# A change to a kernel

A Trainium2 kernel in raw Bass. Each change is traced through the code before it is run; then its result is given, and at the end why.

## The inputs

From the reference program:

~~~python
D_MODEL = 1024
BATCH = 1
SEQ = 256
DEPTH = 2
D_FF = 2816
RWKV_HEADS = 8
RWKV_HEAD_DIM = 64
RWKV_WIDTH = RWKV_HEADS * RWKV_HEAD_DIM
RWKV_DECAY_RANK = 32
RWKV_A_RANK = 32
RWKV_GATE_RANK = 96
MLSTM_HEADS = 4
MLSTM_HEAD_DIM = 128
MLSTM_WIDTH = MLSTM_HEADS * MLSTM_HEAD_DIM
MLSTM_CONV = 4
MLSTM_CHUNK = 128
RWKV_COLS = 3 * RWKV_WIDTH + RWKV_DECAY_RANK + RWKV_A_RANK + RWKV_GATE_RANK
MLSTM_COLS = 4 * MLSTM_WIDTH + 2 * MLSTM_HEADS
GATE_COLS = 2 * D_MODEL
N_IN = RWKV_COLS + MLSTM_COLS + GATE_COLS
RMS_EPS = 1e-6
RWKV_GN_EPS = 64e-5
MLSTM_NORM_EPS = 1e-5
L2_EPS = 1e-12
kernel_name = 'hybrid_rwkv7_mlstm_macaron_adaln'
~~~

The reference program's inputs, by name, type and shape:

~~~text
x: float32 [1, 256, 1024]
c: float32 [1, 1024]
ada_w: float32 [2, 1024, 9216]
ada_b: float32 [2, 9216]
norm_g: float32 [2, 3, 1024]
ffn_w_in: float32 [2, 2, 1024, 5632]
ffn_w_out: float32 [2, 2, 2816, 1024]
mix_w_in: float32 [2, 1024, 5800]
rwkv_mu: float32 [2, 1696]
rwkv_w0: float32 [2, 512]
rwkv_w_up: float32 [2, 32, 512]
rwkv_a0: float32 [2, 512]
rwkv_a_up: float32 [2, 32, 512]
rwkv_g_up: float32 [2, 96, 512]
rwkv_k_k: float32 [2, 512]
rwkv_k_a: float32 [2, 512]
rwkv_r_k: float32 [2, 8, 64]
rwkv_ln_g: float32 [2, 512]
rwkv_ln_b: float32 [2, 512]
mlstm_conv_w: float32 [2, 4, 1024]
mlstm_conv_b: float32 [2, 1024]
mlstm_gate_b: float32 [2, 8]
mlstm_ln_g: float32 [2, 512]
branch_w_rwkv: float32 [2, 512, 1024]
branch_w_mlstm: float32 [2, 512, 1024]
mix_w_out: float32 [2, 1024, 1024]
final_g: float32 [1024]
~~~

## The kernel

This version passes the check below. Parts that the changes do not touch are left out, as marked.

~~~python
from contextlib import ExitStack
import numpy as np
import concourse.bass as bass
from concourse import mybir
F32 = mybir.dt.float32
ALU = mybir.AluOpType
ACT = mybir.ActivationFunctionType
AXX = mybir.AxisListType.X
P = 128
D = 1024
KT = D // P
T = 256
TT = T // P
# ... lines 14 to 19 left out
SLOT = 3 * D
FULLS = 8
END_BANKS = (1, 2, 3, 7)
RW = 512
# ... lines 24 to 30 left out
C_IF = C_O + 512
C_GR = C_IF + 8
C_GM = C_GR + D
PROJ = [
    [(0, 256, 0), (512, 128, 256)],
    [(C_WA, 64, 0), (C_IF, 4, 64), (C_IF + 4, 4, 96), (C_G, 96, 128), (640, 128, 224)],
    [(768, 256, 0), (256, 128, 256)],
    [(384, 128, 0), (1024, 256, 128)],
    [(1280, 256, 0), (C_Q, 128, 256)],
    [(C_Q + 128, 384, 0)],
    [(C_K, 384, 0)],
    [(C_K + 384, 128, 0), (C_V, 256, 128)],
    [(C_V + 256, 256, 0), (C_O, 128, 256)],
    [(C_O + 128, 384, 0)],
]
WIDE = [max(at + w for _, w, at in block) for block in PROJ]
N_PROJ = len(PROJ)
U_GATES = NC + N_PROJ
U_BRANCH = U_GATES + KT
U_OUT = U_BRANCH + 4
# ... lines 51 to 57 stand in the diff
    last, places, held, had = [-1] * RING_CELLS, [], [], []
    def oldest(size, withheld):
        starts = [c for c in range(0, RING_CELLS, size) if not set(range(c, c + size)) & withheld]
        return min(starts, key=lambda c: max(last[c:c + size]))
    withheld = set()
    for u in range(DEPTH * USES):
        if u % USES == HELD_FROM:
            c = oldest(3, set())
            held.append(c)
            had.append(max(last[c:c + 3]))
            withheld = set(range(c, c + 3))
        if u % USES == HELD_TO:
            withheld = set()
        size = CELLS[u % USES]
        c = oldest(size, withheld)
        places.append((c, max(last[c:c + size])))
# ... lines 74 to 76 left out
PAIRS = (("k 1", 2, 0, (2, 0), (2, 128)), ("q 1", 0, 1, (5, 128), (5, 256)), ("mk 0", 2, 0, (6, 0), (6, 128)),
         ("mk 1", 0, 1, (6, 256), (7, 0)),
# ... lines 79 to 82 left out
    i, at = PAIR_NAMES.index(label), 2 if buffers else 1
# ... lines 84 to 120 left out
    before, done = 0.0, []
# ... lines 122 to 136 left out
class Steps:
    def __init__(self, name, numbers, sem):
        self.name, self.sem = name, sem
        self.known = numbers.get(name)
        self.numbers = numbers
        self.count = 0
        self.layer = None
        self.labels = {}
    def step(self, label=None, layer=None):
        self.count += 1
        if label is not None:
            key = (self.layer if layer is None else layer, label)
            assert key not in self.labels, key
            self.labels[key] = self.count
        return self.sem, 1
    def close(self):
        self.numbers[self.name] = self.labels
    def at(self, l, label):
        if self.known is None:
            return self.sem, 1
        return self.sem, self.known[(l, label)]
    def last(self, l=None):
        return self.sem, self.count
def trunk(nc, numbers, x_in, c_in, ada_w, ada_b, norm_g, ffn_w_in, ffn_w_out, mix_w_in, rwkv_mu, rwkv_w0,
          rwkv_w_up, rwkv_a0, rwkv_a_up, rwkv_g_up, rwkv_k_k, rwkv_k_a, rwkv_r_k, rwkv_ln_g, rwkv_ln_b,
          conv_w, conv_b, gate_b, mlstm_ln_g, branch_r, branch_m, w_out, final_g, out):
    with ExitStack() as ctx:
        def sb(name, shape):
            return ctx.enter_context(nc.sbuf_tensor(name, shape, F32))
        def sem(name):
            return ctx.enter_context(nc.semaphore(name))
        def view(flat, *shape):
            names = "abcd"[:len(shape)]
            return flat.rearrange("p (" + " ".join(names) + ") -> p " + " ".join(names),
                                  **dict(zip(names, shape)))
        x = sb("x", [P, KT, T])
        xn = sb("xn", [P, TT, D])
        hT = sb("hT", [P, KT, T])
# ... lines 175 to 181 left out
        gate_c = sb("gate_c", [P, KT])
        shift_c = sb("shift_c", [P, KT])
        scale_c = sb("scale_c", [P, KT])
        cond = sb("cond", [P, KT])
        final_c = sb("final_c", [P, KT])
        ahead_c = sb("ahead_c", [P, 3])
        rs = sb("rs", [P, T])
        rstd = sb("rstd", [P, TT])
# ... lines 190 to 196 left out
        up_g = sb("up_g", [96, RW])
# ... lines 198 to 212 left out
        low_g = sb("low_g", [96, T])
# ... lines 214 to 239 left out
        def group_set(flat):
            return (view(flat[:, 0:1024], 2, TT, 2, P), view(flat[:, 1024:1536], 2, T),
# ... lines 242 to 244 left out
        v_tm = carve(4, TT, P)
        b_tm = carve(4, TT, P)
        region = taken[0]
        k_tm = carve(4, TT, P)
# ... lines 249 to 259 left out
        v_aug = carve(TT, NH, 129)
# ... lines 261 to 266 left out
        mrb = carve(16, 64)
        o64 = carve(16, 32)
        mk = carve(16, P)
# ... lines 270 to 274 left out
        uz = carve(16, P)
        h_s = carve(12, 64)
        qt = view(set_0[:, 1024:2048], 8, P)
# ... lines 278 to 280 left out
        y_squares = view(mrb.rearrange("p a b -> p (a b)"), 2, 8, 64)
# ... lines 282 to 284 left out
        final_diag = view(raw[:, :, :].rearrange("p a b -> p (a b)")[:, 0:D], KT, P)
        scaled = view(arena[:, 0:KT * (T + 1)], KT, T + 1)
        quarters = view(xn[:, :, :].rearrange("p a b -> p (a b)"), 2, 4, 2, P)
        in_sums = view(ada_stage[:, :, :, :].rearrange("p a b c -> p (a b c)"), 2, 4, 4, P)
        in_t_sums = [view(flat, 4, P) for flat in (ada_acc[:, 0, :], ada_acc[:, 1, :], ada_turn[:, :], arena[:, 15616:16128])]
        in_parts = view(xn[:, 1, 0:5 * P], 5, P)
        gate_parts = view(xn[:, 0, 0:4 * P], 4, P)
        shift_tmp = view(xn[:, 0, 0:512], 2, T)
        y_tmp = layer_sets[0][0][2]
        branch_gates = view(ada_stage[:, :, :, :].rearrange("p a b c -> p (a b c)"), KT, 2, T)
        merged = view(xn[:, :, :].rearrange("p a b -> p (a b)"), KT, T)
        yn_r = xn[:, :, 0:512]
        yn_m = xn[:, :, 512:1024]
        ps = ctx.enter_context(nc.psum_tensor("ps", [P, 8, 512], F32))
        def quad(b):
            return view(ps[:, b, :], 4, P)
        def duo(b):
            return view(ps[:, b, :], 2, T)
        slot_full = [sem(f"slot_full{s}") for s in range(FULLS)]
        slot_free = sem("slot_free")
        ada_full = [sem(f"ada_full{s}") for s in range(2)]
        first_full = [sem(f"first_full{s}") for s in range(6)]
        half_full = sem("half_full")
        ada_done = sem("ada_done")
        c_full = sem("c_full")
        x_full = sem("x_full")
        g_full = sem("g_full")
        params_full = sem("params_full")
        stored = sem("stored")
        gu_ready = sem("gu_ready")
        sil_ready = sem("sil_ready")
        hid_ready = sem("hid_ready")
        w_summed = sem("w_summed")
        t_summed = sem("t_summed")
        h_summed = sem("h_summed")
        x_products = sem("x_products")
        z_products = sem("z_products")
        x_copied = sem("x_copied")
        z_copied = sem("z_copied")
        parts_ready = sem("parts_ready")
        PE = Steps("pe_done", numbers, sem("pe_done"))
        DV = Steps("dve_done", numbers, sem("dve_done"))
        AC = Steps("act_done", numbers, sem("act_done"))
        PO = Steps("pool_done", numbers, sem("pool_done"))
        def slot(l, use, size=SLOT):
            at = 1024 * RING[l * USES + use][0]
            return ring[:, at:at + size]
        def full_of(l, use):
            return slot_full[(l * USES + use) % FULLS]
        def t_sums_done(l, name):
            return 4 * (1 + [(None, "start"), (0, "mixer"), (0, "half 1"), (1, "mixer")].index((l, name)))
        def landed(l, use):
            u = l * USES + use
            return full_of(l, use), 16 * sum(FILL[n % USES] for n in range(u % FULLS, u + 1, FULLS))
        def tile_weights(l, place):
            b, at = place
            return view(slot(l, NC + b, 8 * WIDE[b]), 8, WIDE[b])[:, :, at:at + P]
        def pair_weights(l, label):
            _, _, _, top, bottom = PAIRS[PAIR_NAMES.index(label)]
            if bottom is None:
                w = view(slot(l, U_GATES + top, 2048), 2, 8, P)
                return w[:, 0], w[:, 1]
            return tile_weights(l, top), tile_weights(l, bottom)
        def gate_blocks(l, ct):
            flat = slot(l, U_GATES + ct)
# ... lines 350 to 364 left out
            return (2 * l + half) * (PAIRS_FF - 1) + p - 1
        def up_weights(l, half, p):
            return view(slot(l, up_use(half, p), 4096), 8, 2, 2 * P)
        def down_weights(l, half, p):
            return view(slot(l, down_use(half, p), 2048), 2, 2, 4, P)
        def steps_before(l, half):
            return (2 * l + half) * STEPS
        def first_rows(col, n):
            return ada_w[0, n * 512:n * 512 + 512, col:col + BLOCK].rearrange("(k p) n -> p k n", p=P)
        def unit_rows(l, col, n):
            return ada_w[l, n * 256:n * 256 + 256, col:col + WIDE_BLOCK].rearrange("(k p) n -> p k n", p=P)
        def wide_stage(v):
            return view(ada_stage[:, v % 2].rearrange("p a b -> p (a b)"), 2, WIDE_BLOCK)
        def t_hid_done(l, half, p):
            batch = next(n for n, (_, end) in enumerate(T_BATCHES) if p < end)
            return 4 * ((2 * l + half) * len(T_BATCHES) + batch + 1)
        block = ctx.enter_context(nc.Block())
        @block.sync
        def _(sp):
            waited = [0]
            def room(l, use):
                u, before = l * USES + use, RING[l * USES + use][1]
                if before >= 0:
                    sp.wait_ge(slot_free, before + 1)
                waited[0] = max(waited[0], before + 1)
                assert u < FULLS or waited[0] >= u - FULLS + 1, u
            def ffn(l, half):
                win = ffn_w_in[l:l + 1, half, :, :].rearrange("a (k p) (g n) -> p (a k) g n", p=P, g=2)
                for p in range(PAIRS_FF):
                    use, col = up_use(half, p), 2 * P * p
                    room(l, use)
                    rows = slice(KT // 2 if l == half == p == 0 else 0, KT)
                    for g in range(2):
                        sp.dma_start(up_weights(l, half, p)[:, rows, g, :], win[:, rows, g, col:col + 2 * P])\
                          .then_inc(full_of(l, use), 16)
                for p in range(PAIRS_FF):
                    use, row = down_use(half, p), 2 * P * p
                    room(l, use)
                    sp.dma_start(view(slot(l, use, 2048), 2, D),
                                 ffn_w_out[l:l + 1, half, row:row + 2 * P, :].rearrange("a (c p) n -> p (a c) n", p=P))\
                      .then_inc(full_of(l, use), 16)
            sp.dma_start(rows_c[:, :], c_in.rearrange("a (k p) -> (a k) p", p=P)).then_inc(c_full, 16)
            sp.dma_start(xn[:, :, :], x_in.rearrange("b (t p) d -> p (b t) d", p=P)).then_inc(x_full, 16)
            for u in (4, 5, 2, 3, 6, 7):
                sp.dma_start(ada_first[:, u - 2], first_rows(u // 2 * BLOCK, u % 2))\
                  .then_inc(first_full[u - 2], 16)
                if u == 5:
                    win = ffn_w_in[0:1, 0, :, :].rearrange("a (k p) (g n) -> p (a k) g n", p=P, g=2)
                    for g in range(2):
                        sp.dma_start(up_weights(0, 0, 0)[:, 0:KT // 2, g, :], win[:, 0:KT // 2, g, 0:2 * P])\
                          .then_inc(half_full, 16)
            for l in range(DEPTH):
                ll = bass.ds(l, 1)
                ffn(l, 0)
                win = mix_w_in[ll, :, :].rearrange("a (k p) n -> p (a k) n", p=P)
                for b, pieces in enumerate(PROJ):
                    use = NC + b
                    room(l, use)
                    dst = view(slot(l, use, 8 * WIDE[b]), 8, WIDE[b])
# ... lines 424 to 444 stand in the diff
                    sp.dma_start(view(slot(l, use, 2048), 8, 256),
                                 w_out[ll, :, n * 256:n * 256 + 256].rearrange("a (k p) n -> p (a k) n", p=P))\
                      .then_inc(full_of(l, use), 16)
                ffn(l, 1)
            for t in range(TT):
                for n in range(2):
                    sp.wait_ge(*(AC if n else DV).at("end", f"out {t} {n}"))
                    sp.dma_start(out[0, t * P:t * P + P, n * 512:n * 512 + 512], xn[:, t, n * 512:n * 512 + 512])\
                      .then_inc(stored, 16)
            sp.wait_ge(stored, TT * 2 * 16)
        @block.gpsimd
        def _(po):
            def fill(tile, value, label=None):
                if PO.last(None)[1]:
                    po.wait_ge(*PO.last(None))
# ... lines 460 to 469 left out
            for n, value in enumerate((RMS_EPS, GN_EPS, ML_EPS, float(np.log(2.0 ** 8)))):
# ... lines 471 to 496 left out
            def of_chunks(tile):
                for c in range(2):
                    po.wait_ge(*PO.last(None))
                    rows = slice(64 * c, 64 * c + 64)
                    po.tensor_copy(tile[rows, :], full[rows, rows]).then_inc(*PO.step())
            def of_blocks(tile):
                for r in range(4):
                    po.wait_ge(*PO.last(None))
                    rows = slice(32 * r, 32 * r + 32)
                    po.tensor_copy(tile[rows, :], full[rows, rows]).then_inc(*PO.step())
            full = y_r[:, 0, 0:P]
            for n, first in enumerate((0, 1, 0)):
                fill(full, 1.0)
                keep(full, ALU.is_ge, -first, [[1, P]], -1, 0.0)
                diagonal_blocks(full, 64)
                of_chunks(mask_t[:, n, :])
            for n, size in enumerate((16, 32)):
                fill(full, 1.0)
                keep(full, ALU.is_ge, -1, [[-1, P]], 1, 0.0)
                diagonal_blocks(full, size)
# ... lines 517 to 520 left out
            for l in range(DEPTH):
                for half in range(2):
# ... lines 523 to 526 left out
                    for n, (layer, col) in enumerate(ada_blocks(l, half)):
                        for h in range(UNITS):
                            v = ADA_BEFORE[l, half] * UNITS + n * UNITS + h
                            po.wait_ge(ada_done, 4 * (v + 1) if v < 2 else 16 + 2 * (v - 1))
                            if v == 0:
                                po.wait_ge(*landed(0, up_use(0, 1)))
                            if half and n == 0:
                                po.wait_ge(*DV.at(l, "merge 3"))
                            po.dma_start(wide_stage(v), unit_rows(layer, col, h)).then_inc(ada_full[v % 2], 16)
            PO.close()
        @block.scalar
        def _(ac):
            def act(out_, in_, func, label=None, **kw):
                nc.scalar.activation(out_, in_, func, **kw).then_inc(*AC.step(label))
            def scaled_ahead(l, name):
                for k in range(KT):
# ... lines 543 to 562 left out
            def ffn(l, half, before):
                nc.scalar.preload_act_table(ACT.Silu)
                for s in range(STEPS):
# ... lines 566 to 573 left out
                    if s == 0 and before[1] != "start":
# ... lines 575 to 577 left out
                        continue
                    if s == 1 and before[1] != "start":
# ... lines 580 to 582 left out
                        continue
                    if s < 2:
                        ac.wait_ge(gu_ready, n + 1)
                        nc.scalar.activation(sil[:, s, :], ps[:, 4 + s, 0:256], ACT.Silu).then_inc(sil_ready, 1)
                        continue
                    i, (bank_x, _, bank_z), part = pairs_before(l, half, p), up_banks(p), parts[p % 2]
                    ac.wait_ge(x_products, 3 * i + 1)
                    nc.scalar.activation(part[:, 0, :], ps[:, bank_x, 0:256], ACT.Copy).then_inc(x_copied, 1)
# ... lines 591 to 593 left out
                    nc.scalar.activation(part[:, 1, :], ps[:, bank_x, 0:256], ACT.Copy).then_inc(x_copied, 1)
                    ac.wait_ge(z_products, 2 * i + 1)
                    nc.scalar.activation(part[:, 2, :], ps[:, bank_z, 0:256], ACT.Copy).then_inc(z_copied, 1)
                    ac.wait_ge(x_products, 3 * i + 3)
                    nc.scalar.activation(part[:, 3, :], ps[:, bank_x, 0:256], ACT.Copy).then_inc(x_copied, 1)
# ... lines 599 to 604 left out
            def params_of(l, first=0, end=N_PARAM_DMAS):
                def rows(src):
                    return src.rearrange("a (r p) -> (a r) p", p=P)
                ll = slice(l, l + 1)
                params = (
                    (rows_a[R_ADA:R_ADA + 72, :], rows(ada_b[ll, :])),
                    (rows_a[R_NORM:R_NORM + 24, :], norm_g[ll, :, :].rearrange("a n (r p) -> (a n r) p", p=P)),
                    (rows_b[RB_MU:RB_MU + 12, :], rows(rwkv_mu[ll, 0:C_WA])),
                    (rows_b[RB_MUWA:RB_MUWA + 1, 0:64], rwkv_mu[ll, C_WA:C_G]),
                    (rows_b[RB_MUG:RB_MUG + 1, 0:96], rwkv_mu[ll, C_G:C_Q]),
                    (rows_b[RB_W0:RB_W0 + 4, :], rows(rwkv_w0[ll, :])),
                    (rows_b[RB_A0:RB_A0 + 4, :], rows(rwkv_a0[ll, :])),
                    (rows_b[RB_KK:RB_KK + 4, :], rows(rwkv_k_k[ll, :])),
                    (rows_b[RB_KA:RB_KA + 4, :], rows(rwkv_k_a[ll, :])),
                    (rows_b[RB_RK:RB_RK + 4, :], rwkv_r_k[ll, :, :].rearrange("a (r h) n -> (a r) (h n)", h=2)),
                    (rows_b[RB_LNG:RB_LNG + 4, :], rows(rwkv_ln_g[ll, :])),
                    (rows_b[RB_LNB:RB_LNB + 4, :], rows(rwkv_ln_b[ll, :])),
                    (rows_b[RB_CW:RB_CW + 32, :], conv_w[ll, :, :].rearrange("a w (r p) -> (a w r) p", p=P)),
                    (rows_b[RB_CB:RB_CB + 8, :], rows(conv_b[ll, :])),
                    (rows_b[RB_MLG:RB_MLG + 4, :], rows(mlstm_ln_g[ll, :])),
                    (rows_b[RB_BI:RB_BI + 1, 64:68], gate_b[ll, 0:4]),
                    (rows_b[RB_BI:RB_BI + 1, 96:100], gate_b[ll, 4:8]),
                    (up_wa[0:32, :], rwkv_w_up[ll, :, :].rearrange("a r n -> (a r) n")),
                    (up_wa[32:64, :], rwkv_a_up[ll, :, :].rearrange("a r n -> (a r) n")),
                    (up_g[:, :], rwkv_g_up[ll, :, :].rearrange("a r n -> (a r) n")),
# ... lines 630 to 633 left out
            for t in range(TT):
# ... lines 635 to 648 left out
            for l in range(DEPTH):
# ... lines 650 to 655 left out
                def raw_tiles(first, bank, label):
                    ac.wait_ge(*PE.at(l, label))
                    act(raw[:, first:first + 2, 1:T + 1], duo(bank), ACT.Copy, label)
                def conv_tiles(first, bank, label):
                    ac.wait_ge(*PE.at(l, label))
                    act(conv_in[:, first:first + 2, 3:T + 3], duo(bank), ACT.Copy, label)
# ... lines 662 to 673 left out
                def sigmoids(g):
                    ac.wait_ge(*PE.at(l, f"up w {g}"))
                    ac.wait_ge(*PE.at(l, f"up {g}"))
                    for n, (dst, rows) in enumerate(((sw, RB_W0), (aa, RB_A0))):
                        for q in range(2):
                            p = 2 * g + q
                            act(dst[:, q, :], duo(6 + n)[:, q, :], ACT.Sigmoid, f"sigmoids {g}" if n and q else None,
# ... lines 681 to 698 left out
                ac.wait_ge(*PE.at(l, "low rank"))
                act(raw_wa[:, 1:T + 1], ps[0:100, 1, 0:256], ACT.Identity, "low rank w",
                    bias=par_b[0:100, RB_BI:RB_BI + 1])
                act(raw_g[:, 1:T + 1], ps[0:96, 1, 256:512], ACT.Copy, "low rank")
                ac.wait_ge(*PE.at(l, "k 0"))
                act(raw[:, 5, 1:T + 1], duo(0)[:, 1, :], ACT.Copy, "k 0")
# ... lines 705 to 721 left out
                ac.wait_ge(*DV.at(l, "low rank shifted"))
                act(low_wa[0:32, :], low_wa[0:32, :], ACT.Tanh, "tanh")
                act(low_g[:, :], low_g[:, :], ACT.Sigmoid, "low g")
# ... lines 725 to 734 left out
                first_of("mk 0")
                first_of("mk 1")
# ... lines 737 to 741 left out
                act(sig_o[:, 0:2, :], duo(0), ACT.Sigmoid, "o 0")
# ... lines 743 to 746 left out
                for b in range(2):
                    ac.wait_ge(*PE.at(l, f"state {b}"))
                    act(c_aug[:, 2 * b:2 * b + 2, :], duo(4 + b)[:, :, 0:129], ACT.Copy, f"state {b}")
                ac.wait_ge(*PE.at(l, "o 1"))
                act(sig_o[:, 2:4, :], duo(1), ACT.Sigmoid, "o 1")
# ... lines 752 to 758 left out
                def turned(name):
                    ac.wait_ge(*PE.at(l, f"turned {name}"))
                    dst = {"v": v_tm, "b": b_tm, "k": k_tm}[name].rearrange("p q t c -> p (q t) c")
# ... lines 762 to 801 left out
                for n, bank in ((0, 3), (1, 2)):
                    ac.wait_ge(*PE.at(l, f"uz {n}"))
                    act(uz[:, 8 * n:8 * n + 8:2, :], quad(bank), ACT.Copy, f"uz {n}")
# ... lines 805 to 834 left out
            act(rstd[:, :], ps[:, 0, 0:TT], ACT.Sqrt, "root", scale=1.0 / D, bias=eps[:, 0:1])
            ac.wait_ge(*DV.at("end", "rstd"))
            for t in range(TT):
# ... lines 838 to 841 left out
        def _(dv):
# ... lines 843 to 882 left out
            def modulated(l, name):
# ... lines 884 to 886 left out
                for b in range(1, 4):
                    two, k = slice(2 * b, 2 * b + 2), 2 * b + 1
# ... lines 889 to 894 left out
            def squares(l, name):
                for b in range(2):
                    two = slice(2 * b, 2 * b + 2)
# ... lines 898 to 908 left out
            def residual_part(l, name, b, bank=None):
                bank = b if bank is None else bank
                dv.wait_ge(*PE.at(l, f"Y {name} {b}"))
                for k in (2 * b, 2 * b + 1):
                    free(V.scalar_tensor_tensor(x[:, k, :], duo(bank)[:, k % 2, :], gate_c[:, k:k + 1], x[:, k, :],
                                                ALU.mult, ALU.add), f"x {name} {b}" if k % 2 else None)
            def ffn_up(l, half, before):
                for s in range(STEPS):
                    n, p = steps_before(l, half) + s, s - 1
                    if s < 2:
# ... lines 919 to 939 left out
                        continue
                    dst = hidT[:, 2 * p:2 * p + 2, :]
                    i, (bank_x, bank_w, bank_z), part = pairs_before(l, half, p), up_banks(p), parts[p % 2]
                    dv.wait_ge(x_copied, 3 * i + 3)
                    dv.wait_ge(z_copied, i + 1)
                    free(V.tensor_tensor(part[:, 0, :], part[:, 0, :], ps[:, bank_w, 0:256], ALU.add))
                    free(V.tensor_tensor(part[:, 2, :], part[:, 2, :], part[:, 3, :], ALU.add))
                    dv.wait_ge(z_products, 2 * i + 2)
                    V.tensor_tensor(part[:, 1, :], part[:, 1, :], ps[:, bank_z, 0:256], ALU.add).then_inc(parts_ready, 1)
# ... lines 949 to 956 left out
                    free(V.tensor_tensor(dst[:, :, 0:P], part[:, 0, :].rearrange("p (c n) -> p c n", c=2),
                                         ps[:, bank_x, 0:256].rearrange("p (c n) -> p c n", c=2), ALU.mult))
                    V.tensor_tensor(dst[:, :, P:T], part[:, 1, :].rearrange("p (c n) -> p c n", c=2),
                                    part[:, 2, :].rearrange("p (c n) -> p c n", c=2), ALU.mult).then_inc(hid_ready, 1)
# ... lines 961 to 963 left out
            def ffn_down(l, half):
# ... lines 965 to 984 left out
                else:
                    link(l, V.tensor_tensor(mod[:, 64:72], ps[:, 7, 0:8], par_a[:, R_ADA + 64:R_ADA + 72], ALU.add))
                    factors(l, "half 1", 64, None, 0.5, None)
                    if l + 1 == DEPTH:
                        dv.wait_ge(*PE.at(l, "final column"))
                        link(l, V.tensor_copy(final_c[:, :], ps[:, 7, 128:136]))
                        free(V.tensor_tensor(final_diag, ident[:, :].unsqueeze(1).broadcast_to([P, KT, P]),
                                             final_c[:, :].unsqueeze(2).broadcast_to([P, KT, P]),
# ... lines 993 to 1038 left out
            def weight_sums(l, half, p, late):
# ... lines 1040 to 1045 left out
                if not late:
                    dv.wait_ge(*landed(l, up_use(half, p)))
# ... lines 1048 to 1054 left out
            def down_sums(l, half, p):
# ... lines 1056 to 1059 left out
                dv.wait_ge(*landed(l, down_use(half, p)))
# ... lines 1061 to 1132 left out
            for u, stage, full in ((0, ada_stage[:, 0], ada_full[0]), (1, ada_stage[:, 1], ada_full[1]),
                                   (2, ada_first[:, 0], first_full[0]), (3, ada_first[:, 1], first_full[1])):
                acc = ada_acc[:, u // 2, :]
                dv.wait_ge(full, 16)
# ... lines 1137 to 1164 left out
            for l in range(DEPTH):
# ... lines 1166 to 1211 left out
                def pair_sums(label):
# ... lines 1213 to 1215 left out
                    for use in pair_uses(label):
                        dv.wait_ge(*landed(l, use))
# ... lines 1218 to 1226 left out
                def gate_sums_first(ct):
                    a11, a12, a21, a22, s1, s2 = gate_blocks(l, ct)
                    dv.wait_ge(*landed(l, U_GATES + ct))
# ... lines 1230 to 1345 left out
                dv.wait_ge(*AC.at(l, "low rank"))
# ... lines 1347 to 1438 left out
                def power(label):
                    dv.wait_ge(*PE.at(l, label))
                    for g in (1, 0):
                        part = px[:, 1, 8 * g:8 * g + 8]
# ... lines 1443 to 1498 left out
                dv.wait_ge(*PE.at(l, "mrb"))
# ... lines 1500 to 1503 left out
                for n, bank in ((0, 1), (1, 0)):
                    dv.wait_ge(*PE.at(l, f"uz {n}"))
# ... lines 1506 to 1513 left out
                dv.wait_ge(*PE.at(l, "qt"))
# ... lines 1515 to 1546 left out
                def out_weight_sums(p):
# ... lines 1548 to 1551 left out
                    dv.wait_ge(*landed(l, use))
# ... lines 1553 to 1557 left out
                for j in range(4):
                    part = branch_gates[:, 2 * j:2 * j + 2, 1, :]
# ... lines 1560 to 1563 left out
                for j in range(4):
                    two = slice(2 * j, 2 * j + 2)
                    part = branch_gates[:, two, 0, :]
# ... lines 1567 to 1618 left out
        def _(pe):
            def mm(out_, lhsT, rhs, start=True, stop=True, **kw):
                return nc.tensor.matmul(out_, lhsT, rhs, start=start, stop=stop, **kw)
# ... lines 1622 to 1630 left out
            def ahead(l, name, w0, w1, w2):
                pe.wait_ge(*DV.at(l, f"factors {name}"))
                for n, w in enumerate((w0, w1, w2)):
                    for k in range(KT):
# ... lines 1635 to 1641 left out
                        last = mm(ps[:, (4, 7, 5)[n], 0:T + 1], w(k), scaled[:, k, :], start=(k == 0),
                                  stop=(k == KT - 1))
# ... lines 1644 to 1648 left out
            def ada_columns(bank, at, first, blocks, label, start=True):
                red = ada_red[:, first:first + blocks, :].rearrange("p a (b c) -> p (a b) c", c=4)
                for b in range(4):
                    last = mm(ps[32 * b:32 * b + 32, bank, at:at + 4 * blocks], spread[:, :], red[:, :, b],
                              start=start, skip_group_check=not start)
# ... lines 1654 to 1660 left out
            def ffn(l, half, name, before):
# ... lines 1662 to 1667 left out
                def up(s):
                    w = up_weights(l, half, 0)
                    if s == 0:
                        pe.wait_ge(*landed(l, up_use(half, 0)))
# ... lines 1672 to 1676 left out
                    for g in range(first, 2):
                        for k in range(0 if first else KT // 2, KT):
                            if s == g == first:
                                hT_ready(*before, k)
                            last = mm(duo(3 if first else 4 + s)[:, g, :], w[:, k, g, s * P:s * P + P], hT[:, k, :], start=(k == 0),
                                      stop=(k == KT - 1), skip_group_check=not first)
                    last.then_inc(gu_ready, 1)
                def up_pair(p):
# ... lines 1685 to 1691 left out
                    pe.wait_ge(*landed(l, up_use(half, p)))
                    if p > 1:
                        pe.wait_ge(hid_ready, n0 + p)
                    def product(bank, a, b, first=False, final=False):
                        for c in range(2):
                            for j in range(4):
                                last = mm(ps[:, bank, c * P:c * P + P], a[:, j, c * P:c * P + P], b(j),
                                          start=(first and c == j == 0), stop=(final and j == 3), skip_group_check=True)
# ... lines 1700 to 1728 left out
                def down_product(number, p):
# ... lines 1730 to 1736 left out
                    if number == 1:
                        pe.wait_ge(*landed(l, down_use(half, p)))
# ... lines 1739 to 1741 left out
                    for i in range(4):
                        last = mm(quad(bank)[:, i, :], a[:, i, :], b, start=(p == i == 0),
                                  stop=(p == PAIRS_FF - 1), skip_group_check=True)
# ... lines 1745 to 1779 left out
            for t in range(TT):
                for k in range(KT):
# ... lines 1782 to 1793 left out
            def row_columns(n, at):
                pe.wait_ge(*AC.at(None, f"row {n}"))
                for i in range(4):
                    last = mm(ps[:, 3, at + i:at + i + 1], xn[0:1, n, i * P:i * P + P], ident[0:1, 0:1],
                              start=(i == 0), skip_group_check=True)
                return last
            def first_halves(s, halves=(0, 1)):
                w = up_weights(0, 0, 0)
                for g in halves:
                    for k in range(KT // 2):
                        if s == g == 0:
                            hT_ready(None, "start", k)
                        mm(duo(4 + s)[:, g, :], w[:, k, g, s * P:s * P + P], hT[:, k, :], start=(g == k == 0),
                           stop=False, skip_group_check=True)
            pe.wait_ge(*AC.at(None, "cond"))
            pe.wait_ge(*AC.at(None, "x 1 1"))
            ada_row(0, 0, KT).then_inc(*PE.step("row 0"))
# ... lines 1811 to 1825 left out
            for l in range(DEPTH):
# ... lines 1827 to 1830 left out
                def block_of(b):
                    use = NC + b
                    pe.wait_ge(*landed(l, use))
                    return view(slot(l, use, 8 * WIDE[b]), 8, WIDE[b])
                def product(out_, w, cols, tokens=None, after=False):
                    for k in range(KT):
                        if after:
                            hT_ready(l, "half 0", k)
                        if tokens is None:
                            last = mm(out_, w[:, k, cols], hT[:, k, :], start=(k == 0), stop=(k == KT - 1))
                        else:
                            last = mm(out_, hT[:, k, tokens], w[:, k, cols], start=(k == 0), stop=(k == KT - 1))
# ... lines 1843 to 1846 left out
                def tile(bank, n, w, at, rows=P, label=None, after=False):
                    last = product(ps[0:rows, bank, n * 256:n * 256 + 256], w, slice(at, at + rows), after=after)
                    if label is not None:
                        last.then_inc(*PE.step(label))
                def pair(label, begin=True, end=True):
                    _, bank, buffer, _, _ = PAIRS[PAIR_NAMES.index(label)]
                    for use in pair_uses(label):
                        pe.wait_ge(*landed(l, use))
# ... lines 1855 to 1882 left out
                def gates(place):
                    x11, x12, x21, x22 = (lambda j, k=k, t=t: hT[:, k + j, t:t + P] for k in (0, 4) for t in (0, P))
                    t1, t2, t3, t4 = (lambda j, t=t: t[:, j, :] for t in in_t_sums)
                    both = view(ps[:, 6:8, :].rearrange("p a b -> p (a b)"), 8, P)
                    for ct, n in gate_sevenths(place):
                        a11, s4, s3, a22, s1, s2 = gate_blocks(l, ct)
                        a12 = s4
                        if n == 0:
                            pe.wait_ge(*landed(l, U_GATES + ct))
                            pe.wait_ge(*DV.at(l, f"gates {ct - 1} bank read" if ct > 2 else "num read"))
                        elif n == 3:
                            pe.wait_ge(*DV.at(l, f"s3 gates {ct}"))
                        elif n == 4:
                            pe.wait_ge(*DV.at(l, f"s2 gates {ct}"))
                            if ct > 2:
                                pe.wait_ge(*DV.at(l, f"gates {ct - 1}"))
                        elif n == 6:
                            pe.wait_ge(*DV.at(l, f"s4 gates {ct}"))
                        at, w, x_ = ((0, a11, x11), (1, a12, x21), (3, a22, t4), (2, s3, t3), (4, s2, t2), (5, s1, t1),
                                     (6, s4, x22))[n]
                        for j in range(4):
                            last = mm(both[:, at, :], w[:, j, :], x_(j), start=(j == 0), stop=(j == 3))
                            if j == 0 and owed[0]:
                                last.then_inc(slot_free, 1)
                                owed[0] = False
                        if n == 1:
                            last.then_inc(*PE.step(f"gates {ct} a12"))
                        elif n == 3:
                            last.then_inc(*PE.step(f"gates {ct} bank"))
                        elif n == 6:
                            last.then_inc(*PE.step(f"gates {ct}"))
                            owed[0] = True
                def r_up(g):
                    for q in range(2):
                        p = 2 * g + q
                        for n, rows in enumerate((slice(0, 32), slice(32, 64))):
                            last = mm(duo(6 + n)[:, q, :], up_wa[rows, p * P:p * P + P], low_wa[rows, :])
# ... lines 1920 to 1940 left out
                tile(1, 1, w, 128, rows=96, label="low rank")
                tile(0, 1, w, 224, label="k 0")
                owed[0] = True
                pe.wait_ge(*AC.at(l, "low rank w"))
                pe.wait_ge(*DV.at(l, "proj 0"))
                for bank, rows in ((5, slice(64, 68)), (4, slice(96, 100))):
# ... lines 1947 to 1954 left out
                pe.wait_ge(*DV.at(l, "low rank shifted"))
# ... lines 1956 to 1959 left out
                pe.wait_ge(*AC.at(l, "low rank"))
# ... lines 1961 to 1984 left out
                pair("mk 0")
# ... lines 1986 to 1988 left out
                pair("mk 1")
                owed[0] = True
                w = block_of(7)
                pe.wait_ge(*DV.at(l, "mk 0"))
                def values(half, at, *tiles):
                    for t in tiles:
                        last = product(ps[:, 2 + t, half * 256:half * 256 + 256], w, slice(at, at + 256),
                                       slice(t * P, t * P + P))
# ... lines 1997 to 2004 left out
                for h in range(NH):
                    rows = slice(32 * h, 32 * h + 32)
# ... lines 2007 to 2010 left out
                for n, (row, c) in enumerate(((c_, 0), (c_, 1), (en, 0), (en, 1), (wi, 0))):
# ... lines 2012 to 2014 left out
                pe.wait_ge(*DV.at(l, "mk 1"))
# ... lines 2016 to 2035 left out
                for h in range(NH):
                    if h % 2 == 0:
                        pe.wait_ge(*DV.at(l, f"weights {h // 2}"))
                    last = mm(duo(4 + h // 2)[:, h % 2, 0:129], wk[:, h, :], v_aug[:, 0, h, :])
# ... lines 2040 to 2059 left out
                chunks = [slice(64 * c, 64 * c + 64) for c in range(2)]
                def turned_heads():
                    pe.wait_ge(*DV.at(l, "m normed"))
                    for h in range(NH):
                        for c in range(2):
                            last = turn(duo(4 + h // 2)[:, h % 2, c * P:c * P + P], yn_m[:, c, h * P:h * P + P])
                        if h % 2:
                            last.then_inc(*PE.step(f"y_m {h // 2}"))
                heads = [(q, t, h, slice(64 * h, 64 * h + 64)) for q in range(4) for t in range(TT) for h in range(2)]
                quarter = [slice(32 * r, 32 * r + 32) for r in range(4)]
                def home(c, h):
                    return chunks[(c + h) % 2]
                def turned(name):
                    source = {"v": lambda q, t: raw[:, 8 + q, 1 + t * P:1 + t * P + P],
                              "b": lambda q, t: sets[q // 2][3][:, 0, q % 2, t * P:t * P + P],
                              "k": lambda q, t: sets[q // 2][3][:, 1, q % 2, t * P:t * P + P]}[name]
                    for q in range(4):
                        for t in range(TT):
                            at = 64 * (2 * q + t)
                            for h, hh in enumerate(chunks):
                                last = nc.tensor.transpose(ps[:, h, at:at + 64], source(q, t)[hh], ident[hh, hh])
# ... lines 2081 to 2095 left out
                for q, t, h, hh in heads:
                    ar, bt, kt, hats = sets[q // 2]
                    at = 64 * (2 * q + t)
                    for r, rows in enumerate(quarter):
                        begin = t * P + 64 * (r // 2)
                        last = mm(ps[rows, h, at + 32 * (1 - r % 2):at + 64], ar[hh, q % 2, t, 0, rows],
                                  bt[hh, q % 2, begin:begin + 32 + 32 * (r % 2)])
                last.then_inc(*PE.step("n"))
                gates("n")
                def products_mk(g):
                    ar, bt, kt, hats = sets[g]
                    for q, t, h, hh in heads[0:8]:
                        at = P * (2 * q + t)
                        for c in range(2):
                            last = mm(ps[home(c, h), 4 + h, at:at + P], kt[hh, q, t * P + 64 * c:t * P + 64 * c + 64],
                                      ar[hh, q, t, :, chunks[c]])
# ... lines 2112 to 2146 left out
                for q in range(4):
                    for t in range(TT):
# ... lines 2149 to 2159 left out
                for q, t, h, hh in heads:
                    i, at = 4 * q + 2 * t + h, 64 * (2 * q + t)
                    for c in range(2):
                        last = mm(ps[chunks[c], 4 + h, at:at + 64], mk[home(c, h), i, 0:64], v_tm[home(c, h), q, t, hh])
# ... lines 2164 to 2168 left out
                for q, t, h, hh in heads:
                    ar, bt, kt, hats = sets[q // 2]
                    at = 64 * (2 * q + t)
                    for c in range(2):
                        last = mm(ps[home(c, h), 4 + h, at:at + 64], bt[hh, q % 2, t * P + 64 * c:t * P + 64 * c + 64],
                                  ar[hh, q % 2, t, 1, chunks[c]])
                last.then_inc(*PE.step("mrb"))
# ... lines 2176 to 2179 left out
                for n, banks in enumerate(((3, 1), (2, 0))):
                    for e in range(4 * n, 4 * n + 4):
                        at = e % 4 * P
                        for h in range(2):
                            for c in range(2):
                                last = mm(ps[home(c, h), banks[h], at:at + P], xf[chunks[c], 2 * e + h, :],
                                          az[chunks[c], 2 * e + h, :])
                    last.then_inc(*PE.step(f"uz {n}"))
                gates("i")
                pe.wait_ge(*AC.at(l, "uz 1"))
                pe.wait_ge(*DV.at(l, "uz 1"))
                def chunks_of(t, first, end):
                    return range(max(2 * t, first), min(2 * t + 2, end))
                for q, t, h, hh in heads:
                    for c in chunks_of(t, 1, 3):
                        last = mm(ps[hh, 1 + c, 64 * q:64 * q + 64], uz[home(c, h), 4 * q + 2 * t + h, 0:64],
                                  b_tm[home(c, h), q, t, hh])
                last.then_inc(*PE.step("gt"))
                for q in range(4):
                    for t in range(TT):
                        for n in range(2):
                            for h, hh in enumerate(chunks):
                                for c in chunks_of(t, 0, 3):
                                    at, rows = 64 * (q + 4 * (c // 2)), home(c, h)
                                    dst = ps[hh, c % 2, at:at + 64]
                                    if n == 0:
                                        mm(dst, b_tm[rows, q, t, hh], uz[rows, 4 * q + 2 * t + h, 64:128], stop=False)
# ... lines 2207 to 2217 stand in the diff
                    return ps[:, 4 + h, (4 * t + q) * 64:(4 * t + q) * 64 + 64]
                def chain_step(c):
                    for q in range(4):
                        for h in range(2):
                            hh = slice(64 * h, 64 * h + 64)
                            at = 256 * (c - 1) + 64 * q
                            last = mm(ps[hh, 2, at:at + 64], gt_s[hh, 2 * q + c - 1, :], state(q, c)[hh, :])
                    last.then_inc(*PE.step(f"chain {c}"))
                gates("j")
# ... lines 2227 to 2248 stand in the diff
                        cc = chunks[c % 2]
# ... lines 2250 to 2260 stand in the diff
                            last = turn(duo(2 + b)[:, p % 2, t * P:t * P + P], yn_r[:, t, p * P:p * P + P])
                    last.then_inc(*PE.step(f"y turned {b}"))
                def branch(n, j, y, label):
                    use = U_BRANCH + 2 * n + j // 2
                    if j % 2 == 0:
                        pe.wait_ge(*landed(l, use))
                    w = view(slot(l, use, 2048), 4, 512)
                    for i in range(2):
                        at = (2 * j + i) % 4 * P
                        for k in range(4):
                            last = mm(duo(4 + j)[:, i, :], w[:, k, at:at + P], y[:, k, :], start=(k == 0),
                                      stop=(k == 3))
                            if i == k == 0 and owed[0]:
                                last.then_inc(slot_free, 1)
                                owed[0] = False
# ... lines 2276 to 2290 left out
                def out_pair(p):
                    w = view(slot(l, U_OUT + p, 2048), 8, 2, P)
# ... lines 2293 to 2306 left out
                for p in range(3):
                    both, a11, a12, a22, s1, s2, s3, s4 = out_pair(p)
                    pe.wait_ge(*landed(l, U_OUT + p))
# ... lines 2310 to 2333 left out
                w = view(slot(l, U_OUT + 3, 2048), 8, 256)
                pe.wait_ge(*landed(l, U_OUT + 3))
                for i in range(2):
                    for k in range(KT):
                        last = mm(duo(6)[:, i, :], w[:, k, i * P:i * P + P], merged[:, k, :], start=(k == 0),
                                  stop=(k == KT - 1))
# ... lines 2340 to 2348 left out
            for b in range(4):
                pe.wait_ge(*DV.at(DEPTH - 1, f"x half 1 {b}"))
                if b == 3:
                    pe.wait_ge(*DV.at(DEPTH - 1, "end squares"))
                    for n in range(2):
                        for t in range(TT):
                            last = mm(ps[:, 0, t:t + 1], hT[:, n, t * P:t * P + P], ones[:, 0:1],
                                      start=(n == t == 0), stop=(n == 1), skip_group_check=True)
                    last.then_inc(*PE.step("sum"))
                for k in (2 * b, 2 * b + 1):
                    for t in range(TT):
# ... lines 2360 to 2380 left out
~~~

## The check

Each version is built for the chip and then run in the instruction-level simulator with its race detector on. The run must end, and the outputs must be finite and agree with the reference within bounds. A version can fail by a data race, a semaphore race, a deadlock, NaN or inf, wrong values, a read of memory that it has not written, or a refusal by the build. The simulator fills memory that was never written with NaN and refuses most reads of bytes that still belong to an earlier tile. The race detector takes semaphore waits and drains, with what follows from them, as order. Queue order serves between TensorE's matmuls and transposes, except in the row-tile case below; on another engine it does not order a compute instruction's write after an earlier compute instruction's read, whatever the distance. It also counts as data races, when nothing orders them, two engines on one PSUM bank and 32-partition quadrant, reads included; two matmuls from different row tiles of one tiling mode into one bank and quadrant; and two Pool instructions in which different Q7 cores both read or both write the same 16 partitions, the cores being counted from each operand's start partition. A wait on an engine's compute instruction covers its earlier compute instructions. Most reads of SBUF or PSUM bytes last written under another tensor's name are refused, padding included.

## Change 1, to the kernel above

~~~diff
--- before.py
+++ after.py
@@ -51,7 +51,8 @@
 N_MIX = N_PROJ + KT + 4 + 4
 USES = NC + N_MIX + NC
 FFN_FILL, FFN_CELLS = [2] * PAIRS_FF + [1] * PAIRS_FF, [4] * PAIRS_FF + [2] * PAIRS_FF
-FILL = FFN_FILL + [len(b) for b in PROJ] + [2] * KT + [1] * 4 + [1] * 4 + FFN_FILL
+PIECES, IN_FLIGHT = 8, 3
+FILL = FFN_FILL + [len(b) for b in PROJ] + [PIECES] * KT + [PIECES] * 2 + [1] * 2 + [1] * 4 + FFN_FILL
 CELLS = FFN_CELLS + [3] * (N_PROJ + KT + 4) + [2] * 4 + FFN_CELLS
 HELD_FROM, HELD_TO = NC + 4, U_BRANCH + 2
 def ring_places():
@@ -424,21 +425,33 @@
                     for col, width, at in pieces:
                         sp.dma_start(dst[:, :, at:at + width], win[:, :, col:col + width])\
                           .then_inc(full_of(l, use), 16)
+                def paced(use, n):
+                    full, all_landed = landed(l, use)
+                    if n >= IN_FLIGHT:
+                        sp.wait_ge(full, all_landed - 16 * (PIECES - 1 - n + IN_FLIGHT))
                 for ct in range(KT):
                     use = U_GATES + ct
                     room(l, use)
-                    for n, col in enumerate((C_GR, C_GM)):
-                        sp.dma_start(view(slot(l, use, 2048), 2, 8, P)[:, n],
-                                     win[:, :, col + ct * P:col + ct * P + P]).then_inc(full_of(l, use), 16)
+                    for n in range(PIECES):
+                        col, k = (C_GR, C_GM)[n % 2] + ct * P, slice(n // 2 * 2, n // 2 * 2 + 2)
+                        paced(use, n)
+                        sp.dma_start(view(slot(l, use, 2048), 2, 8, P)[:, n % 2, k],
+                                     win[:, k, col:col + P]).then_inc(full_of(l, use), 16)
                 for n in range(4):
                     use = U_BRANCH + n
                     cols = slice(n % 2 * 512, n % 2 * 512 + 512)
                     room(l, use)
                     if use == HELD_TO:
                         sp.wait_ge(*DV.at(l, "qt"))
-                    sp.dma_start(view(slot(l, use, 2048), 4, 512),
-                                 (branch_m, branch_r)[n // 2][ll, :, cols].rearrange("a (k p) n -> p (a k) n", p=P))\
-                      .then_inc(full_of(l, use), 16)
+                    dst = view(slot(l, use, 2048), 4, 512)
+                    source = (branch_m, branch_r)[n // 2][ll, :, cols].rearrange("a (k p) n -> p (a k) n", p=P)
+                    if FILL[use] == 1:
+                        sp.dma_start(dst, source).then_inc(full_of(l, use), 16)
+                        continue
+                    for i in range(PIECES):
+                        k, part = i // 2, slice(i % 2 * 256, i % 2 * 256 + 256)
+                        paced(use, i)
+                        sp.dma_start(dst[:, k:k + 1, part], source[:, k:k + 1, part]).then_inc(full_of(l, use), 16)
                 for n in range(4):
                     use = U_OUT + n
                     room(l, use)
@@ -2207,11 +2220,6 @@
                                     else:
                                         last = mm(dst, k_tm[rows, q, t, hh], v_tm[rows, q, t, hh], start=False)
                 last.then_inc(*PE.step("h"))
-                for q, t, h, hh in heads:
-                    i, at = 4 * q + 2 * t + h, (2 * q + t) * 64
-                    for c in range(2):
-                        last = mm(ps[hh, 4 + c, at:at + 64], uz[home(c, h), i, 0:64], mrb[home(c, h), i, :])
-                last.then_inc(*PE.step("qt"))
                 def state(q, c):
                     return h_s[:, 3 * q, :] if c == 1 else s_s[:, 2 * q + c - 2, :]
                 def y_of(q, t, h):
@@ -2227,22 +2235,34 @@
                 pe.wait_ge(*AC.at(l, "h"))
                 pe.wait_ge(*DV.at(l, "gt"))
                 chain_step(1)
-                pe.wait_ge(*DV.at(l, "qt"))
-                for q in range(4):
-                    for t in range(TT):
-                        for n in range(2):
-                            for h, hh in enumerate(chunks):
-                                for c in range(2):
-                                    i, rows, dst = 4 * q + 2 * t + h, home(c, h), y_of(q, t, h)[chunks[c], :]
-                                    if n == 0:
-                                        mm(dst, mrb[rows, i, :], uz[rows, i, 64:128], start=q == t == 0,
-                                           skip_group_check=True)
-                                    else:
-                                        mm(dst, mk[rows, i, 64:128], v_tm[rows, q, t, hh], start=False,
-                                           skip_group_check=True)
+                for q, t, h, hh in heads:
+                    i, at = 4 * q + 2 * t + h, (2 * q + t) * 64
+                    for c in range(2):
+                        last = mm(ps[hh, 4 + c, at:at + 64], uz[home(c, h), i, 0:64], mrb[home(c, h), i, :])
+                last.then_inc(*PE.step("qt"))
+                def y_inside():
+                    for q in range(4):
+                        for t in range(TT):
+                            for n in range(2):
+                                for h, hh in enumerate(chunks):
+                                    for c in range(2):
+                                        i, rows, dst = 4 * q + 2 * t + h, home(c, h), y_of(q, t, h)[chunks[c], :]
+                                        if n == 0:
+                                            mm(dst, mrb[rows, i, :], uz[rows, i, 64:128], start=q == t == 0,
+                                               skip_group_check=True)
+                                        else:
+                                            mm(dst, mk[rows, i, 64:128], v_tm[rows, q, t, hh], start=False,
+                                               skip_group_check=True)
+                gates("k")
                 pe.wait_ge(*DV.at(l, "chain 1"))
                 chain_step(2)
-                gates("k")
+                pe.wait_ge(*DV.at(l, "qt"))
+                y_inside()
+                pe.wait_ge(*AC.at(l, "low g"))
+                for b in range(2):
+                    for p in (2 * b, 2 * b + 1):
+                        last = mm(duo(b)[:, p % 2, :], up_g[:, p * P:p * P + P], low_g[:, :])
+                    last.then_inc(*PE.step(f"g {b}"))
                 pe.wait_ge(*DV.at(l, "chain 2"))
                 for q, t, h, hh in heads:
                     for c in chunks_of(t, 1, 4):
@@ -2250,11 +2270,6 @@
                         last = mm(y_of(q, t, h)[cc, :], qt[hh, 2 * q + t, cc], state(q, c)[hh, :],
                                   start=False, stop=True, skip_group_check=True)
                 last.then_inc(*PE.step("y"))
-                pe.wait_ge(*AC.at(l, "low g"))
-                for b in range(2):
-                    for p in (2 * b, 2 * b + 1):
-                        last = mm(duo(b)[:, p % 2, :], up_g[:, p * P:p * P + P], low_g[:, :])
-                    last.then_inc(*PE.step(f"g {b}"))
                 def y_turned(b):
                     for p in (2 * b, 2 * b + 1):
                         for t in range(TT):
~~~

### Trace

1. Hunks in order.
 - `FILL`: 8 increments instead of 2 for each gate use, and 8 instead of 1 for the first two branch uses. This feeds `landed` and the `slot_full` totals.
 - `paced`, on the SP queue: a new wait on the use's own `slot_full` semaphore.
 - Gate loads: each use goes from two DMAs to eight, in `[P, 2, P]` pieces.
 - Branch loads: uses U_BRANCH and U_BRANCH+1 go in eight `[P, 1, 256]` pieces. The other two stay whole.
 - PE: the qt matmuls (banks 4, 5) leave the place after "h".
 - PE: qt now follows `chain_step(1)`. `gates("k")` (banks 6, 7) goes before `chain_step(2)` (bank 2). `y_inside` (banks 4, 5) comes after it. The g products (banks 0, 1) move before the wait on "chain 2".
 - PE: the old g block after "y" is removed.

2. Sizes. `D_FF` is 2816, so there are 11 pairs of 256 and NC = 22. With 10 projections, U_GATES = 32, U_BRANCH = 40, U_OUT = 44 and USES = 70. The list is 22 + 10 + 8 + 2 + 2 + 4 + 22 = 70 long. Entries 32..39 are 8, 40..41 are 8, and 42..47 are 1. This agrees with eight DMAs in the gate loop and with the `if FILL[use] == 1` branch. The consumers' totals match the increments posted.

3. Does every piece cover its bytes once? Gate n=0 takes C_GR rows k 0:2 and n=1 takes C_GM rows 0:2. n=4 takes C_GR 4:6, and n=7 takes C_GM 6:8. Destination `[:, n % 2, k]` and source `win[:, k, col:col + P]` are both `[P, 2, P]`. Branch i=0 is k 0, columns 0:256; i=3 is k 1, columns 256:512; i=7 is k 3, columns 256:512. Both tile 4 x 512 exactly. Coverage closes: no byte is left unwritten and none is written twice.

4. Pacing numbers for use 32 in layer 0. The semaphore is `slot_full[0]`. Uses 0, 8, 16 and 24 hold 2, 2, 1 and 2 fills (PROJ[2] has two pieces), in all 7, so the base is 112. `all_landed` is 16 * 15 = 240.
 - n = 0, 1, 2: no wait, three DMAs issued.
 - n = 3: `240 - 16 * (8 - 1 - 3 + 3)` = 128, the base plus one DMA.
 - n = 5: 160, the base plus three, with five issued.
 - n = 7: 192, the base plus five, with seven issued.
 All targets are reachable from DMAs already issued by SP, so pacing does not hang.

5. Which increments meet the wait at 128? Pieces 0, 1 and 2 are all outstanding and each was issued with `.then_inc(full_of(l, use), 16)` on the same semaphore. Nothing waits between them. The Trainium skill's DMA page says that completion is not FIFO per issuing engine, and that a DMA's increment comes as up to 16 separate engine completions. Two DMAs in flight on one semaphore can therefore fill each other's count. Here 128 may be met by piece 0, by piece 1 or 2, or by a mixture. At n = 7 the value 192 may be met by any five of the seven pieces that are not already forced to be complete. This is a wait that different increments can meet.

6. Is the ambiguity harmless because nothing reads data on that wait? The PE still waits for `landed`, which is 240, so the data it reads has all arrived, and the values stay right. The semaphore check concerns the wait itself, however, and no other line orders piece 0's increment before piece 1's. Do the printed DMA waits elsewhere have this form? The ffn loads put two DMAs on one semaphore and are waited for at the full total. `stored` is waited for only at `TT * 2 * 16`. Those waits need every increment issued so far. The assertion `waited[0] >= u - FULLS + 1` keeps one semaphore from carrying two uses with unresolved order. The new wait has no such protection, so the suspicion stands.

7. Does the branch pacing add another? Use 40 is also on `slot_full[0]`, with `all_landed` 240 + 128 = 368. At n = 3 it waits for 256, again one of three outstanding. The same finding applies. SP then reaches use 42 and waits for DV "qt". All gate uses were issued before that wait, so PE can run `gates("k")`, and qt needs no branch weights.

8. PE order of qt. Qt reads `uz` and `mrb`, both covered by the retained waits on AC and DV "uz 1" and earlier labels. Its output banks 4 and 5 are next written by `y_inside`, after `pe.wait_ge(*DV.at(l, "qt"))`. PE now waits for DV "gt" before issuing qt. If DV made "gt" after its own wait on PE "qt", that would be a cycle. The "gt" lines of DV are left out, and eight unseen lines stand before its printed wait for "qt". No cycle is shown.

9. `gates("k")` before `chain_step(2)`. It waits on DV labels such as `s2 gates {ct}`. DV must produce these before it waits for PE "chain 2", or both would stop. The DV lines and the sevenths table are left out, so this remains open. Bank 6/7 outputs do not meet bank 2 or banks 4/5.

10. g before "y". `duo(b)` is bank 0 or 1, last written by "h". The wait on AC "h" stands before `chain_step(1)`, and the later DV "chain 1" and "qt" waits also precede g. Any DV read of banks 0/1 for "chain 2" is in unseen lines; `h_s` with 12 blocks fits a complete SBUF copy. The wait on AC "low g" moves with the block. `up_g` and `low_g` are unchanged, and y accumulates in banks 4/5, untouched by g's start flags. `start=q == t == 0` of `y_inside` still comes before the accumulating y products.

11. Weighing. Steps 8 to 10 leave only unproved possibilities behind omitted lines. Steps 5 and 7 give a printed fault that arises on any schedule: SP waits for a partial total while three or more same-semaphore DMAs are unordered. It occurs already at use 32 in layer 0, before the moved PE code runs. The forecast is a semaphore race at the first paced wait.

Verdict before the run: it fails with a semaphore race (chance of passing: 22 in 100).

### Result

The version failed with a semaphore race.

~~~text
SemaphoreRace: SP (I-149) waits for semaphore $100 slot_full0 >= 128, which can be met by SP (I-145) (incremented it to 128) and also by SP (I-147) (incremented it to 160): on hardware the wait may pass after either.
~~~

## Trying a fix

Steps 4 to 7 found this fault: I-145 (to 128) and I-147 (to 160) are among three unordered pieces on `slot_full0`, so 128 names none of them. A repair must count every increment issued so far: wait at n = 3 and 6 only, for 160 and 208 at use 32. The branch pieces share `paced`.

~~~diff
--- before.py
+++ after.py
@@ -428,6 +428,6 @@
                 def paced(use, n):
                     full, all_landed = landed(l, use)
-                    if n >= IN_FLIGHT:
-                        sp.wait_ge(full, all_landed - 16 * (PIECES - 1 - n + IN_FLIGHT))
+                    if n and n % IN_FLIGHT == 0:
+                        sp.wait_ge(full, all_landed - 16 * (PIECES - n))
                 for ct in range(KT):
                     use = U_GATES + ct
~~~

Pieces now go in groups of three, three and two. Each wait needs all increments issued before it, and later ones are ordered after it, so no alternative increment can meet it; at most three pieces of a use stay in flight. Consumer totals and ring space are unchanged. The remaining risk is the moved PE code: left-out DV lines may wait for "chain 2" before serving `gates("k")`, a deadlock the first message would have hidden. Chance of passing: 75 in 100.

The patched version failed with a data race.

~~~text
PsumBankConflict: PSUM bank conflict (core 0): PE WRITE(ps) and the earlier PE WRITE(ps) both use PSUM bank 4, partitions 64-95, and nothing orders them: the earlier instruction is PE instruction #2412 and engine PE is only synchronized with PE instructions through #2350. PSUM collision: two Tensor Engine matmuls from different row tiles (stationary operands at SBUF partitions 64 and 0, tiling mode 64x64) write the same PSUM bank quadrant (partitions 64-127 and 64-127) without ordering. The PE array runs different row tiles of one tiling mode concurrently; on trn2 this is NRT error 1004 (PSUM_COLLISION) at 4 or more fp32 columns per matmul and silently wrong sums at 1-2 columns. Order the two with a semaphore wait, or put them on different banks. (neuron-cc's scheduler fences such pairs, in a pass concourse does not run; Tile serializes the accesses to each PSUM bank.)
[cut]
~~~

### A second try, on top of the first

The semaphore race is gone; a fault it hid now shows. After #2350, `y_inside` issues 64 matmuls; if that is `chain_step(2)`'s last, #2412 is the 62nd: q 3, t 1, n 1, h 0, c 1. It writes bank 4, partitions 64-127, from SBUF partition 64. The product before "y" with h = 0 and `cc = chunks[1]` writes there from partition 0, through `qt[hh, ...]`. Formerly `y_inside` preceded `chain_step(2)`, so the wait on DV "chain 2" likely covered it; moving it behind that step lost this. Bank 5 has the mirrored pair. The g block follows `y_inside`, so PE waiting for its own "g 1" covers all 64 and keeps the new order; moving `y_inside` back would undo part of the change.

~~~diff
--- before.py
+++ after.py
@@ -2264,4 +2264,5 @@
                         last = mm(duo(b)[:, p % 2, :], up_g[:, p * P:p * P + P], low_g[:, :])
                     last.then_inc(*PE.step(f"g {b}"))
+                pe.wait_ge(*PE.at(l, "g 1"))
                 pe.wait_ge(*DV.at(l, "chain 2"))
                 for q, t, h, hh in heads:
~~~

A wait on "g 1" covers every earlier PE instruction, so both row-tile pairs, in banks 4 and 5, become ordered before the first y product. The label exists already, no count changes, and PE waits only for work already issued, so no cycle arises. The other moved blocks keep matching row tiles: qt and `y_inside` agree bank by bank. What remains is a left-out consumer of "y" or "g", or the cut part of the message naming something else. Chance of passing: 84 in 100.

The patched version passed the check.

The run confirms both patches together in the simulator (not run on a chip). They cure both faults but add more order than needed: "y" also waits for the g products, where a step on `y_inside` would serve, and groups of three replace the sliding window. "A repair must count every increment issued so far" holds here, where the pieces share one semaphore and are unordered among themselves. As a rule it is too strict, since an uncounted increment may also be ordered after the counted ones. Separate semaphores could keep the window. That DV "chain 2" covered `y_inside` was a guess at left-out lines.

## Why change 1 failed

A wait for a count is sound where an increment that it did not count is ordered after the wait, or after the increments that it counted. The semaphore message shows it broken: I-147 is ordered after neither. The Trainium skill's DMA page gives the reason. Before the change SP waited on no partial fill.

The second rule comes from the bank message: queue order does not order matmuls from different row tiles of one tiling mode into one bank and quadrant. The place of `y_inside` before `chain_step(2)` had protected it, most likely through the wait on DV "chain 2".

On a chip this ambiguity would only loosen the pacing. PE reads after `landed`, at 240, when every increment issued so far on that semaphore has arrived, and `room` keeps the semaphore's next use out until then. So for this fault only the checker objects; not run on a chip.

The trace in hindsight. The forecast was right. Steps 4 and 5 decided it; 112, 128, 160 and 240 recount correctly.

Step 11 is false: "Steps 8 to 10 leave only unproved possibilities behind omitted lines". Printed lines show the second fault, which the first try's run then reported. Step 10 rested on queue order between `y_inside` and the y products, which come from different row tiles on partitions 64-127 of banks 4 and 5.

Steps 8 to 10 also leaned on left-out lines; the patched version's pass settles the doubts about "gt", `gates("k")` and banks 0/1 for the simulator.

To carry over. When DMAs are paced on a shared semaphore, check that each increment a wait does not count is ordered after the wait or after the increments it counts. When matmuls move behind the step through which a wait covered them, check whether later matmuls from another row tile of the same tiling mode into that bank and quadrant are still ordered after them.
